# A change to a kernel

A Trainium2 kernel in raw Bass. Each change is traced through the code before it is run; then its result is given, and at the end why.

## The inputs

From the reference program:

~~~python
D_MODEL = 1024
BATCH = 1
SEQ = 512
DEPTH = 2
HEAD_DIM = 64
N_MEM = 256
MEM_HEADS = 4
MEM_WIDTH = MEM_HEADS * HEAD_DIM
RWKV_HEADS = 12
RWKV_WIDTH = RWKV_HEADS * HEAD_DIM
DECAY_LORA = 64
AAA_LORA = 64
GATE_LORA = 128
SHIFT_WIDTH = 3 * RWKV_WIDTH + DECAY_LORA + AAA_LORA + GATE_LORA
A_IN_WIDTH = SHIFT_WIDTH + MEM_WIDTH
A_OUT_WIDTH = RWKV_WIDTH + MEM_WIDTH
DIL_GROUPS = ((128, 1), (512, 4), (2048, 16))
DIL_HEADS_PER_GROUP = 4
DIL_HEADS = DIL_HEADS_PER_GROUP * len(DIL_GROUPS)
DIL_WIDTH = DIL_HEADS * HEAD_DIM
DIL_BLOCK = 128
B_IN_WIDTH = DIL_WIDTH + MEM_WIDTH
B_OUT_WIDTH = DIL_HEADS_PER_GROUP * HEAD_DIM + MEM_WIDTH
D_FF = 2816
CONV_WIDTH = 3
ROPE_THETA = 10000.0
RMS_EPS = 1e-6
LNX_EPS = 64e-5
NEG_INF = -1e30
N_A = DEPTH // 2
N_B = DEPTH - N_A
kernel_name = "yoco_rwkv7_dilated_memory_convffn"
~~~

The reference program's inputs, by name, type and shape:

~~~text
x: float32 [1, 512, 1024]
mem: float32 [1, 256, 1024]
attn_norm: float32 [2, 1024]
a_w_in: float32 [1, 1024, 2816]
a_mu: float32 [1, 2560]
a_w0: float32 [1, 768]
a_w2: float32 [1, 64, 768]
a_a0: float32 [1, 768]
a_a2: float32 [1, 64, 768]
a_g2: float32 [1, 128, 768]
a_k_k: float32 [1, 768]
a_k_a: float32 [1, 768]
a_r_k: float32 [1, 12, 64]
a_lnx_w: float32 [1, 768]
a_lnx_b: float32 [1, 768]
a_w_out: float32 [1, 1024, 1024]
kv_norm: float32 [1024]
kv_w: float32 [1024, 1536]
kv_k_norm: float32 [64]
b_w_in: float32 [1, 1024, 1024]
b_q_norm: float32 [1, 64]
b_w_out: float32 [1, 512, 1024]
mem_norm: float32 [2, 1024]
mem_w_kv: float32 [2, 1024, 512]
mem_q_norm: float32 [2, 64]
mem_k_norm: float32 [2, 64]
ffn_norm: float32 [2, 1024]
ffn_w_up: float32 [2, 1024, 5632]
ffn_conv_w: float32 [2, 3, 5632]
ffn_conv_b: float32 [2, 5632]
ffn_w_down: float32 [2, 2816, 1024]
~~~

## The kernel

This version passes the check below. Parts that the changes do not touch are left out, as marked.

~~~python
from contextlib import ExitStack
import numpy as np
import concourse.bass as bass
from concourse import mybir
F32 = mybir.dt.float32
F32R = mybir.dt.float32r
ALU = mybir.AluOpType
ACT = mybir.ActivationFunctionType
AX = mybir.AxisListType
P = 128
HP = P // 2
T = 512
D = 1024
KD = D // P
HD = 64
NMEM = 256
MEMH = 4
PAIRS = 6
CHUNK = 64
NCH = T // CHUNK
CP = NCH // 2
PAD = CHUNK + 1
LEVELS = 5
FF = 2816
FT = FF // P
RES = 4
SLOTS = 4
SLOTW = FT // 2 * P
TILEW = KD * P
LNX_EPS = 64e-5
# ... lines 31 to 36 stand in the diff
QK_TILES = 14
N_SPLIT = N_OUTA + SLOTS
QW = TILEW // 4
QSLOTS = 3
Q0 = 4 * N_OUTA
HALF = FT // 2
UPS = 2 * HALF
U_QM0, U_MK0, U_MK1, U_QM1, U_Q, U_K, U_END = 0, 2, 4, 6, 8, 14, 20
C_ID, C_ONE, C_BLK, C_ROT, C_TRI, C_ID64, C_SEL, C_LEV = 0, 128, 256, 384, 512, 640, 704, 708
C_RESET = C_LEV + (LEVELS + 1) * CHUNK
# ... lines 47 to 78 left out
def trunk(nc, xT, memT, consts, params, ropes, masks, w_small, w_mem, w_pairs, w_ring, outT):
    ctx = ExitStack()
    with ctx:
        def sb(name, shape):
            return ctx.enter_context(nc.sbuf_tensor(name, shape, F32))
        made = {}
        def sem(name):
            if name not in made:
                made[name] = ctx.enter_context(nc.semaphore(name))
            return made[name]
        y = sb("y", [P, KD, T])
        ring = sb("ring", [P, SLOTS, SLOTW])
# ... lines 91 to 101 left out
        with ExitStack() as rwkv_layer:
            h_lo = tensor(rwkv_layer, "h_lo", [P, KD, T], F32R)
            h_hi = tensor(rwkv_layer, "h_hi", [P, KD, T], F32R)
            q_hi = tensor(rwkv_layer, "q_hi", [P, QSLOTS, QW], F32R)
# ... lines 106 to 108 left out
        w_hi = tensor(ctx, "w_hi", [P, 2, SLOTW], F32R)
        w_lo = tensor(ctx, "w_lo", [P, 2, SLOTW], F32R)
        with ExitStack() as mlp_layer:
# ... lines 112 to 115 left out
            z_raw = tensor(mlp_layer, "z_raw", [P, 2, T])
            conv = tensor(mlp_layer, "conv", [P, 4, T])
            silu = tensor(mlp_layer, "silu", [P, 2, T])
# ... lines 119 to 152 left out
        OUT_B_ORDER = 2, 3, 0, 1
        def out_b_operand(k):
            if k < 2:
                return out_b_dil_hi[:, k, :], out_b_dil_lo[:, k, :]
            return out_b_mem_hi[:, k - 2, :], out_b_mem_lo[:, k - 2, :]
        cosT, sinT = rope[:, 0, :], rope[:, 1, :]
        ident = cst[:, C_ID:C_ID + P]
        ones = cst[:, C_ONE:C_ONE + P]
# ... lines 161 to 175 left out
        at = [0]
# ... lines 177 to 200 left out
        WA = part(2, CP, 2, HD)
        Gm = part(2, CP, 4, CHUNK)
        tri_d = part(2, CP, 2, P)
        X, XT, Y1 = part(2, CP, CHUNK), part(2, CP, CHUNK), part(2, CP, CHUNK)
        CT = part(2 * LEVELS, CP, CHUNK)
        PQ = part(2, CP, 2, HD)
        MT, Rp, S = part(NCH, HD), part(NCH, CHUNK), part(NCH, HD)
# ... lines 208 to 218 left out
        at[0] = rw_late
        hn_a = (part(2, NMEM), part(2, NMEM), part(2, NMEM))
        memx = part(KD, NMEM)
        memh = [part(KD, NMEM)]
        at[0] = rw_late + 12 * T
        qm_a, qm_sq, lora_raw = part(2, T), part(2, T), part(2, T)
        x_sq = [lora, sig_g, kx, rx, vx, aa, lora_raw[:, 0, :], lora_raw[:, 1, :]]
        memh.append(part(KD, NMEM))
        wmem = [part(KD, 2 * MEMH * HD), part(KD, 2 * MEMH * HD)]
        acc, mem_rs = part(T), part(NMEM)
        at[0] = rw_late + 27 * T
        mem_first = part(2, T)
        at[0] = rw_late + 38 * T
        mem_second = part(2, T)
        at[0] = rw_late + 35 * T
        mem_first_turned = part(2, T)
        psum = ctx.enter_context(nc.psum_tensor("bank", [P, 8, T], F32))
# ... lines 236 to 242 stand in the diff
        mem_turned = [a.rearrange("p t (h u) -> p t h u", u=P) for a in (mem_first_turned, y[:, 4:6, :])]
        def mem_scale(l, i):
# ... lines 245 to 252 left out
        landed = [sem(f"landed{i}") for i in range(SLOTS)]
        used = sem("ring_used")
# ... lines 255 to 261 stand in the diff
        def blocks(a, v, odd):
            return a.rearrange("p (n w b) -> p n w b", w=2, b=2 << v)[:, :, odd, :]
        def flat2(a):
            return a.rearrange("p a b c -> p (a b c)")
        def tokens(c, p):
            return slice(2 * c * CHUNK + p * CHUNK, 2 * c * CHUNK + (p + 1) * CHUNK)
        def head(hh):
            return slice(HD * hh, HD * hh + HD)
# ... lines 270 to 273 left out
        def stats(k, p, b=None):
            at = 16 + 4 * k + 2 * p
            return stat[:, at:at + 2] if b is None else stat[:, at + b:at + b + 1]
# ... lines 277 to 303 left out
        def _(sp):
            sp.dma_start(par[:, :], params).then_inc(sem("tables_in"), 16)
            sp.dma_start(cst[:, 0:C_BLK], consts[:, 0:C_BLK]).then_inc(sem("tables_in"), 16)
            sp.dma_start(y[:, 0:4, :], xT[:, 0:4, :]).then_inc(sem("x_in"), 16)
            def ring_tile(n, i, wide=False):
                w = SLOTW if wide else TILEW
                sp.dma_start(ring[:, i, 0:w], w_ring[bass.ds(n, 1), :, 0:w].rearrange("a p w -> (a p) w"))\
                  .then_inc(landed[i], 16)
            ring_tile(0, 0)
            sp.dma_start(y[:, 4:8, :], xT[:, 4:8, :]).then_inc(sem("x_rest_in"), 16)
            ring_tile(1, 1)
            sp.dma_start(memx, memT).then_inc(sem("mem_in"), 16)
            sp.dma_start(cst[:, C_BLK:], consts[:, C_BLK:]).then_inc(sem("mem_in"), 16)
            for n in range(2, SLOTS):
                ring_tile(n, n)
            for l in range(2):
                sp.dma_start(wmem[l], w_mem[l]).then_inc(sem(f"wmem_in{l}"), 16)
            sp.dma_start(ws, w_small[0, :, 0:P]).then_inc(sem("ws_in"), 16)
            sp.dma_start(wg, w_small[0, :, P:2 * P]).then_inc(sem("wg_in"), 16)
            sp.wait_ge(used, N_OUTA)
            for i in range(3):
                sp.dma_start(ring[:, i, 0:TILEW], w_pairs[0, i]).then_inc(sem(f"wp_in{i}"), 16)
            with sp.Fori(1, PAIRS) as j:
# ... lines 327 to 346 stand in the diff
                turns = (n1 - n0) // SLOTS
                if turns > 1:
                    with sp.Fori(0, turns) as i:
# ... lines 350 to 354 left out
            def one(n, like):
                if isinstance(n, int) and n < N_MLP0 + SLOTS:
                    sp.wait_ge(used, n - 2 * SLOTS + 1)
                else:
                    sp.wait_ge(sem("w_lo"), n - (N_SPLIT + SLOTS - 1))
# ... lines 360 to 367 left out
            sp.wait_ge(sem("x_up"), 3 * KD)
            sp.dma_start(rope[:, :, :], ropes).then_inc(sem("tables_in"), 16)
            def turn_halves(v):
                sp.wait_ge(sem("hn_sqd"), U_Q + v + 1)
                if v >= 2:
                    sp.wait_ge(sem("rope_sin"), v - 1)
# ... lines 374 to 389 left out
                sp.wait_ge(sem("x_up"), 5 * KD + m + 1)
# ... lines 391 to 393 left out
        def _(pe):
            def mm(out, lhsT, rhs, first=True, last=True):
                return nc.tensor.matmul(out, lhsT, rhs, start=first, stop=last, skip_group_check=True)
# ... lines 397 to 402 left out
            def split_product(out, n, hi, lo, kn, base=0, ready=None, between=lambda k: None, read=None):
                for k in range(kn):
# ... lines 405 to 407 left out
                    ks = slice(base + k * P, base + (k + 1) * P)
# ... lines 409 to 414 left out
            def quarter(out, j, g, first, last):
                n = g if j is None else Q0 + 12 * j + g
                w = (g if j is None else Q0 + g) % QSLOTS
                pe.wait_ge(sem("q_split"), n + 1)
                for b in range(2):
                    k, ks = 2 * (g % 4) + b, slice(b * P, (b + 1) * P)
# ... lines 421 to 423 left out
                    mm(out, q_hi[:, w, ks], h_lo[:, k, :], False, False)
                    q = mm(out, q_lo[:, w, ks], h_hi[:, k, :], False, last and b == 1)
                return q
            def quartered_tile(out, n):
                for g in range(4 * n, 4 * n + 4):
                    quarter(out, None, g, g % 4 == 0, g % 4 == 3).then_inc(used if g % 4 == 3 else sem("q_used"), 1)
            pe.wait_ge(sem("tables_in"), 32)
            def head_sums(u):
# ... lines 432 to 434 left out
                elif u >= U_QM1 + 2:
                    pe.wait_ge(sem("hn_e"), scale_count(u) - 2)
                for r in range(RES):
                    q = mm(bank[2 + u % 2][:, 2 * r:2 * r + 2], residues(squares_of(u))[:, r, :], head_sel)
# ... lines 439 to 444 stand in the diff
            q.then_inc(sem("mem_ss"), 1)
            pe.wait_ge(sem("x_acc"), KD - 1)
# ... lines 447 to 454 stand in the diff
                pe.wait_ge(sem(f"wmem_in{l}"), 16)
                for i in range(2):
                    u = (U_MK0, U_MK1)[l] + i
                    pe.wait_ge(sem("hn_sqd"), u - 1)
                    for k in range(KD):
                        pe.wait_ge(sem("memh"), l * KD + k + 1)
                        q = mm(bank[u % 2][:, 0:NMEM], wmem[l][:, k, i * P:(i + 1) * P], memh[l][:, k, :], k == 0, k == KD - 1)
                    q.then_inc(sem("mk_mm"), 1)
            def memory_values(l, i):
                for k in range(KD):
                    q = mm(bank[mem_v_banks[l][i]][:, 0:NMEM], memh[l][:, k, i * P:(i + 1) * P],
# ... lines 466 to 470 left out
            def mem_scores(l, c):
# ... lines 472 to 478 left out
                else:
                    pe.wait_ge(sem("mv_out"), 2)
# ... lines 481 to 510 left out
                    pe.wait_ge(sem("w_sig"), 1)
# ... lines 512 to 531 left out
            def w1_product(j):
                pe.wait_ge(sem("gr_ev"), 4 * j)
                pe.wait_ge(sem("tok_sb"), 3 * j - 1)
                for hh in range(2):
                    for c in range(CP):
                        for p in range(2):
                            at = (hh * CP + c) * CHUNK
                            q = mm(bank[7][head(p), at:at + CHUNK], Gm[head(p), hh, c, G_KA, :], Vtok[head(p), c, head(hh)])
                q.then_inc(sem("w1_mm"), 1)
            def inverse_y(j, v, post):
                pe.wait_ge(sem("ct"), LEVELS * j + (v + 1 - LEVELS))
                if v == 0:
# ... lines 544 to 562 stand in the diff
                            o = bank[5][head(p), at:at + CHUNK // 2].rearrange("p (n b) -> p n b", b=2 << v)
                            if v < LEVELS - 1:
                                q = mm(o, XT[head(p), hh, c, :], blocks(Y1[head(p), hh, c, :], v, 0))
                            else:
                                q = mm(o, Y1[head(p), hh, c, :], blocks(XT[head(p), hh, c, :], v, 1))
                q.then_inc(sem("dx_mm"), 1)
            def pq_product(j):
                pe.wait_ge(sem("dx_add"), LEVELS * j)
                pe.wait_ge(sem("w1_sb"), j)
                pe.wait_ge(sem("tok_sb"), 3 * j)
                for hh in range(2):
                    for c in range(CP):
                        for p in range(2):
                            q = mm(bank[4 + hh][head(p), c * P:(c + 1) * P], XT[head(p), hh, c, :],
                                   WA[head(p), hh, c, :, :].rearrange("p a d -> p (a d)"))
                    q.then_inc(sem("pq_mm"), 1)
            def gram(j, half):
# ... lines 580 to 584 left out
                else:
                    pe.wait_ge(sem("gr_ev"), 4 * j + 2)
                for c in range(2 * half, 2 * half + 2):
                    for i, f in enumerate((Kf, Bf)):
                        for p in range(2):
                            for hh in range(2):
                                at = (c % 2) * 2 * P + i * P
                                q = mm(bank[2 + hh][head(p), at:at + P], f[head(hh), 2 * c + p, :],
                                       AR[head(hh), :, 2 * c + p, :])
                q.then_inc(sem("gr_mm"), 1)
# ... lines 595 to 627 left out
                q.then_inc(sem("yi_mm"), 1)
# ... lines 629 to 636 left out
            def outputs_state(j, c):
                if c == 1:
                    pe.wait_ge(sem("rp_sb"), j)
                    pe.wait_ge(sem("yi_mm"), j)
# ... lines 641 to 653 left out
            def pieces(a):
                return lambda c: flat(a)[:, c * P:(c + 1) * P]
            def y_to_features(j):
                pe.wait_ge(sem("yn"), j - 1)
                for c in range(CP):
                    q = nc.tensor.transpose(bank[6][:, c * P:(c + 1) * P], yc[:, c, :, :].rearrange("p h d -> p (h d)"), ident)
                q.then_inc(sem("yt_mm"), 1)
            def step(j, front, back, post, fill):
                if front:
# ... lines 663 to 666 left out
                    for i in range(2):
                        mm(bank[i][:, :], ws[head(i), :], lora[head(i), :]).then_inc(sem("lora_mm"), 1)
# ... lines 669 to 680 stand in the diff
                        pe.wait_ge(sem("a_sig"), j + 1)
# ... lines 682 to 691 stand in the diff
                        if post:
                            pe.wait_ge(sem("y_ln"), j - 1)
                        mm(bank[6][:, :], wg, sig_g).then_inc(sem("g_mm"), 1)
                        pe.wait_ge(sem("rk"), j)
                        pe.wait_ge(sem("w1_sb"), j)
# ... lines 697 to 699 left out
                if front:
                    gram(j, 0)
                if back:
                    if front:
# ... lines 704 to 709 left out
                for c in range(1, NCH):
# ... lines 711 to 722 left out
                    if front and c == 4:
                        to_tokens(j, 0, pieces(Bf), "bf", j + 1, "tok_sb", 3 * j + 1)
                    if front and c == 5:
                        to_tokens(j, 1, pieces(AR[:, 0, :, :]), "ar", 2 * j + 2, "tok_sb", 3 * j + 2)
                    if not front:
# ... lines 728 to 730 left out
            def quarters(j):
                def one(g):
                    t, b = g // 4, KRV_BANKS[g // 4]
                    if g == 8:
                        pe.wait_ge(sem("shifted"), 3 * j + 3)
                    quarter(bank[b][:, :], j, g, g % 4 == 0, g % 4 == 3)\
# ... lines 737 to 742 stand in the diff
                if g in (2, 5, 8, 10):
                    mem_outputs(0, (g - 1) // 3)
                if g in (0, 2, 5, 8):
# ... lines 746 to 752 stand in the diff
                step(j, True, True, True, quarters(j))
            ready_k = [k for k in range(KD) if k not in (PAIRS - 2, PAIRS - 1)]
            todo = [(m, k) for m in (2, 3, 0, 1) for k in ready_k]
            def early(i):
# ... lines 757 to 759 left out
                if k == 0:
                    pe.wait_ge(landed[m], 16 * ((N_OUTA + m) // SLOTS + 1))
                    if m == 0:
                        pe.wait_ge(sem("rp_sb"), PAIRS)
                mm(bank[m][:, :], ring[:, m, k * P:(k + 1) * P], y[:, k, :], k == 0, False)
            pe.wait_ge(sem("y_out"), PAIRS - 2)
            pe.wait_ge(sem("gr_ev"), 4 * PAIRS)
# ... lines 767 to 769 left out
            def split_ready(n):
                pe.wait_ge(sem("w_lo"), n - (N_SPLIT - 1))
            def out_slices(m, ks, last):
                n = N_OUTA + m
                split_ready(n)
                for i, k in enumerate(ks):
                    pe.wait_ge(sem("y_split"), early_slices.index(k) + 1 if k in early_slices else KD)
# ... lines 777 to 798 left out
                pe.wait_ge(sem("xsq"), KD * (q + 2))
                mm(bank[7][:, :], ones, y[:, KD - 1, :], False, True).then_inc(sem("x_ss"), 1)
            def mlp(l, h_at):
                for half in range(2):
                    up, down = mlp_tiles(l, half)
                    g0 = FT * l + HALF * half
# ... lines 805 to 818 left out
                    with pe.Fori(0, 2) as i:
                        for b in range(SLOTS):
                            split_ready(SLOTS * i + (down + b))
                            pe.wait_ge(sem("x_up"), SLOTS * i + (KD * e + b - 1))
                            for k in range(HALF):
                                if b == 0:
                                    pe.wait_ge(sem("z"), g0 + k + 1)
                                ks = slice(k * P, (k + 1) * P)
# ... lines 827 to 835 left out
                pe.wait_ge(sem("xsq"), 3 * KD)
# ... lines 837 to 860 left out
                    pe.wait_ge(sem("da_sm"), 2 * n)
# ... lines 862 to 871 left out
            for s in range(20):
# ... lines 873 to 900 left out
                q.then_inc(used, 1)
            values_to_tokens(5)
            def weights(n):
# ... lines 904 to 910 left out
                for b, qs in ((0, range(0, 4)), (0, range(4, 6)), (1, range(4, 6)), (1, range(0, 4))):
                    for q in qs:
                        at = weight_block(b, q)
# ... lines 914 to 917 left out
            def outputs(n):
# ... lines 919 to 925 left out
                for q in range(6):
                    for b in range(2):
                        s = 2 * i + b + (4 * (q - 3) if q >= RES else 0)
                        at = weight_block(b, q)
                        m = mm(bank[7][head(b), 0:P], vtok[:, q if q < RES else r, s * HD:(s + 1) * HD],
# ... lines 931 to 957 stand in the diff
            def root(out, in_, count, eps):
                return nc.scalar.activation(out, in_, ACT.Sqrt, bias=eps, scale=1.0 / count)
            def copy(out, in_):
                return nc.scalar.activation(out, in_, ACT.Copy)
            act.wait_ge(sem("tables_in"), 32)
# ... lines 963 to 981 stand in the diff
            def stream_root(e):
# ... lines 983 to 988 stand in the diff
            def head_out(u):
                raw, sq, _, n = heads_of(u)
# ... lines 991 to 993 left out
                copy(raw, bank[u % 2][:, 0:n])
                nc.scalar.activation(sq, bank[u % 2][:, 0:n], ACT.Square).then_inc(sem("hn_sqd"), 1)
# ... lines 996 to 1009 left out
            copy(lora[HD:P], kx[HD:P]).then_inc(sem("lora_in"), 1)
            nc.scalar.activation(sig_g, rx, ACT.Sigmoid).then_inc(sem("lora_in"), 1)
            def memory_value(l, i):
                act.wait_ge(sem("mv_mm"), 2 * l + i + 1)
                copy(mem_v[:, l, i, :], bank[mem_v_banks[l][i]][:, 0:NMEM]).then_inc(sem("mv_out"), 1)
            for i in range(2):
                head_out(U_MK0 + i)
            for k in range(KD):
                act.wait_ge(sem("x_norm"), k + 3)
                copy(h_hi[:, k, :], y[:, k, :]).then_inc(sem("in_hi"), 1)
# ... lines 1020 to 1039 left out
            def mem_turned_out(l, c):
# ... lines 1041 to 1044 left out
                for t in range(2):
                    act.wait_ge(sem("ma_tr"), 2 * g + t + 1)
                    copy(mem_turned[l][:, t, :, :], bank[b + t][:, :].rearrange("p (h u) -> p h u", u=P)).then_inc(sem("ma_pt"), 1)
            def mem_output(l, c):
                g = RES * l + c
                act.wait_ge(sem("ma_o"), g + 1)
                for i in range(2):
                    q = copy(mem_result(l, i, c), bank[mem_banks[l][2]][:, i * P:(i + 1) * P])
                q.then_inc(sem("ma_y"), 1)
            for i in range(2):
                mem_exps(0, i)
                memory_value(1, i)
# ... lines 1057 to 1064 stand in the diff
                    act.wait_ge(sem("fs"), j)
                else:
# ... lines 1067 to 1072 left out
            def step(j, front, back, post):
                if front:
                    act.wait_ge(sem("lora_mm"), 2 * j + 1)
                    if back:
                        act.wait_ge(sem("cc"), j)
                    nc.scalar.activation(lw[:, :, 1:], bchunks(bank[0][:, :]), ACT.Sigmoid, bias=pcol(j, PW0))\
                        .then_inc(sem("w_sig"), 1)
                    act.wait_ge(sem("lora_mm"), 2 * j + 2)
# ... lines 1081 to 1084 left out
                        mem_turned_out(0, 0)
                        mem_exps(0, 2)
# ... lines 1087 to 1095 stand in the diff
                        act.wait_ge(sem("k2"), j)
                    nc.scalar.activation(fa, aa, ACT.Identity, scale=pcol(j, KAP), bias=dcol(j, KAP)).then_inc(sem("fa"), 1)
# ... lines 1098 to 1101 left out
                        act.wait_ge(sem("fs"), j)
                    nc.scalar.activation(e_pos, cc, ACT.Exp, scale=DECAY)
# ... lines 1104 to 1109 stand in the diff
                if front:
                    act.wait_ge(sem("krv_mm"), 3 * j + 1)
# ... lines 1112 to 1120 left out
                if front:
# ... lines 1122 to 1126 left out
                    nc.scalar.activation(sc1, kkr, ACT.Square).then_inc(sem("kk_sq"), 1)
# ... lines 1128 to 1136 left out
                if back:
# ... lines 1138 to 1140 left out
                    copy(gate, bank[6][:, :]).then_inc(sem("g_sb"), 1)
                if front:
                    act.wait_ge(sem("krv_mm"), 3 * j + 2)
# ... lines 1144 to 1151 left out
                    act.wait_ge(sem("krv_mm"), 3 * j + 3)
# ... lines 1153 to 1196 left out
                copy(w_hi[:, n % 2, 0:w], weights_of(n, w)).then_inc(sem("w_hi"), 1)
# ... lines 1198 to 1211 left out
                        act.wait_ge(sem("x_up"), KD * e + m + 1)
                        gained_high(G_ATTN1, m)
                        nc.scalar.activation(residues(y[:, m, :]), by_residue(x[:, m, :]), ACT.Square).then_inc(sem("xsq"), 1)
# ... lines 1215 to 1217 left out
                        act.wait_ge(sem("x_up"), KD * e + m + 1)
                        gained_high((G_FFN0, G_FFN1)[e // 3], m, in_hi)
                        nc.scalar.activation(y[:, m, :], x[:, m, :], ACT.Square).then_inc(sem("xsq"), 1)
# ... lines 1221 to 1228 left out
            def mlp(l):
                for half in range(2):
                    up, down = mlp_tiles(l, half)
                    g0 = FT * l + HALF * half
# ... lines 1233 to 1245 left out
                        nc.scalar.activation(silu[:, b, :], conv[:, 2 * b, :], ACT.Silu).then_inc(sem("silu"), 1)
                        act.wait_ge(sem("z_raw"), p + (g0 + 1))
# ... lines 1248 to 1258 left out
                copy(w_hi[:, n % 2, 0:w], ring[:, i, 0:w]).then_inc(sem("w_hi"), 1)
            mlp(0)
            act.wait_ge(sem("sq_sum"), 2 * (KD - 2))
            def heads_raw(u):
                act.wait_ge(used, N_QM1 + u - U_QM1 + 1)
# ... lines 1264 to 1270 left out
                src = by_residue(bank[u % 2][:, :])
                nc.scalar.activation(dst, src, ACT.Identity, scale=gain)
                nc.scalar.activation(residues(squares_of(u)), src, ACT.Square).then_inc(sem("hn_sqd"), 1)
            def values_raw(i):
                act.wait_ge(used, N_V + i + 1)
# ... lines 1276 to 1280 left out
                copy(residues(b_raw[:, i % 2, :]), by_residue(bank[4 + i % 2][:, :])).then_inc(sem("v_raw"), 1)
            def operand_high(k):
                copy(out_b_operand(k)[0], y[:, k, :]).then_inc(sem("in_hi"), 1)
            def exps(n):
                p = n % 2
                act.wait_ge(sem("da_nb"), n + 1)
                for b in range(2):
                    nc.scalar.activation(sm[n % 3][:, b, :], sm[n % 3][:, b, :], ACT.Exp, bias=stats(1, p, b), scale=HD ** -0.5,
                                         accum_out=stats(2, p, b)).then_inc(sem("da_exp"), 1)
            for s in range(20):
                if s == 1:
# ... lines 1292 to 1310 stand in the diff
                    mem_exps(1, v)
                if 1 <= v <= RES:
                    mem_turned_out(1, v - 1)
                if v < 0:
                    heads_raw(unit(s))
                else:
# ... lines 1317 to 1323 stand in the diff
                        operand_high(k)
            def weights(n):
# ... lines 1326 to 1328 left out
                for b, at in ((0, 0), (1, 8 * P)):
                    act.wait_ge(sem("da_tr"), 3 * n + (1, 3)[b])
                    copy(pT[:, p, at:at + T], bank[(4, 6)[b]][:, :]).then_inc(sem("da_pt"), 1)
            def output(n):
                r, i, _ = step_of(n)
                act.wait_ge(sem("da_o"), 2 * n + 2)
                copy(by_residue(y[:, i, :])[:, r, :], bank[7][:, 0:P]).then_inc(sem("da_y"), 1)
# ... lines 1336 to 1348 left out
        def _(dve):
# ... lines 1350 to 1369 left out
                dve.wait_ge(sem("w_hi"), n - (N_SPLIT - 1))
# ... lines 1371 to 1387 left out
                dve.wait_ge(sem("xsq"), k + 1)
                if k > 1:
                    dve.wait_ge(sem("x_acc"), k - 1)
                V.tensor_tensor(acc, x_sq[0] if k == 1 else acc, x_sq[k], ALU.add).then_inc(sem("x_acc"), 1)
# ... lines 1392 to 1480 left out
                    dve.wait_ge(sem("w_sig"), j + 1)
# ... lines 1482 to 1571 left out
                        dve.wait_ge(sem("yi_mm"), j)
# ... lines 1573 to 1578 left out
                            dve.wait_ge(sem("gr_mm"), 2 * j + (half + 1))
                            V.tensor_tensor(flat2(Gm[:, hh, 2 * half:2 * half + 2, :, :]), bank[2 + hh][:, :],
                                            flat2(tri_d[:, hh, 2 * half:2 * half + 2, :, :]), ALU.mult).then_inc(sem("gr_ev"), 1)
# ... lines 1582 to 1593 left out
                        dve.wait_ge(sem("out_half"), m // 2 + 1)
# ... lines 1595 to 1597 left out
                        dve.wait_ge(sem("x_up"), KD * (e - 1) + m + 1)
                    elif m == 0:
                        dve.wait_ge(sem("x_in"), 32)
                    V.tensor_tensor(x[:, m, :], bank[out_bank(e, m)][:, :], x[:, m, :], ALU.add).then_inc(sem("x_up"), 1)
# ... lines 1602 to 1613 left out
            dve.wait_ge(sem("y_split"), len(early_slices))
# ... lines 1615 to 1619 left out
            def mlp(l, in_at):
                for half in range(2):
                    up, down = mlp_tiles(l, half)
                    g0 = FT * l + HALF * half
                    def up_pair(p, q):
                        b = (g0 + q) % 2
                        for s in range(2):
                            c, u = conv[:, 2 * b + s, :], up_raw[:, 2 * b + s, :]
# ... lines 1628 to 1630 left out
                            dve.wait_ge(used, 2 * p + (up + s + 1))
# ... lines 1632 to 1634 left out
                            for lag in (1, 2):
                                if lag == 1:
                                    dve.wait_ge(sem("conv_own"), 2 * p + (2 * g0 + s + 1))
                                else:
                                    dve.wait_ge(sem("conv_one"), 2 * p + (2 * g0 + s + 1))
                                V.scalar_tensor_tensor(out=c[:, lag:T], in0=u[:, 0:T - lag],
# ... lines 1641 to 1646 stand in the diff
                    residual(down, 3 * l + 1 + half, 1)
            mlp(0, 2 * KD)
# ... lines 1649 to 1690 left out
                                       mask[:, r, :], 1.0, -3e38, ALU.add, ALU.max, stats(0, p, b)).then_inc(sem("da_sm"), 1)
            def softmax_bound(n):
                p = n % 2
                dve.wait_ge(sem("da_sm"), 2 * n + 2)
# ... lines 1695 to 1749 left out
            dve.wait_ge(sem("w_lo"), N_OUTB + 2 - N_SPLIT)
            operand_low(2)
            operand_low(3)
            residual(N_OUTB, 3, 0.5)
            mlp(1, 0)
        @block.gpsimd
        def _(pool):
            G = nc.gpsimd
# ... lines 1758 to 1774 stand in the diff
                    pool.wait_ge(sem("krv_mm"), 3 * j)
                elif (g - QSLOTS) % 4 == 3:
                    pool.wait_ge(sem("krv_mm"), 3 * j + (g - QSLOTS) // 4 + 1)
                else:
                    o = g - QSLOTS
# ... lines 1780 to 1787 stand in the diff
                split_quarter(None, g)
            for k in range(KD):
                pool.wait_ge(sem("in_hi"), KD + k + 1)
                G.tensor_tensor(h_lo[:, k, :], y[:, k, :], h_hi[:, k, :].bitcast(F32), ALU.subtract).then_inc(sem("h_ready"), 1)
            G.memset(flat(lw)[:, 0:NCH * PAD:PAD], 0.0).then_inc(sem("zeroed"), 1)
            for g in range(QSLOTS):
                split_quarter(0, g)
            pool.wait_ge(sem("mv_mm"), 4)
            G.tensor_copy(tri_d[:, :, :, 0, :], tri.unsqueeze(1).unsqueeze(1).to_broadcast([P, 2, CP, P]))
            def every(a):
                return a.unsqueeze(1).unsqueeze(1).to_broadcast([P, 2, CP, CHUNK])
            def step(j, front, back, post):
                if front:
                    for g in range(QSLOTS) if back else ():
                        split_quarter(j, g)
                if back:
# ... lines 1804 to 1808 left out
                    pool.wait_ge(sem("gr_ev"), 4 * j)
                    if post:
                        pool.wait_ge(sem("pq_mm"), 2 * j - 2)
                    G.tensor_tensor(XT, Gm[:, :, :, G_BA, :], every(level(0)), ALU.mult).then_inc(sem("xt_in"), 1)
                    pool.wait_ge(sem("xt_in"), 2 * j - 1)
                    G.tensor_tensor(XT, XT, every(ident64), ALU.add).then_inc(sem("xt_in"), 1)
# ... lines 1815 to 1835 left out
                if front:
# ... lines 1837 to 1840 left out
                    G.tensor_tensor(bb, kkr, aa, ALU.mult).then_inc(sem("bb"), 1)
# ... lines 1842 to 1844 left out
                if front:
                    pool.wait_ge(sem("d2"), 2 * j + 2)
                    if back:
                        pool.wait_ge(sem("gr_ev"), 4 * j)
# ... lines 1849 to 1857 left out
            for i, k in enumerate(early_slices):
# ... lines 1859 to 1862 left out
                G.tensor_tensor(out_high[k], y[:, k, :], ones[:, 0:1].to_broadcast([P, T]), ALU.mult).then_inc(sem("q_high"), 1)
                pool.wait_ge(sem("q_high"), Q0 + 12 * PAIRS + i + 1)
                G.tensor_tensor(out_low[k], y[:, k, :], out_high[k].bitcast(F32), ALU.subtract).then_inc(sem("y_split"), 1)
            def sum_squares(q):
                for m in range(1, KD - 1):
                    pool.wait_ge(sem("xsq"), KD * (q + 1) + m + 1)
                    if m > 1:
                        pool.wait_ge(sem("sq_sum"), (KD - 2) * q + m - 1)
                    G.tensor_tensor(y[:, 0, :], y[:, 0, :], y[:, m, :], ALU.add).then_inc(sem("sq_sum"), 1)
            def mlp(l):
# ... lines 1873 to 1878 stand in the diff
                        if not isinstance(p, int) or g0 + p >= 2:
                            pool.wait_ge(sem("z"), p + (g0 - 1))
                        G.tensor_tensor(z_raw[:, b, :], silu[:, b, :], conv[:, 2 * b + 1, :], ALU.mult).then_inc(sem("z_raw"), 1)
# ... lines 1882 to 1885 left out
            pool.wait_ge(sem("w_lo"), N_QM1 + 2 - N_SPLIT)
            for s in range(20):
                u = unit(s)
                if U_Q <= u < U_END:
# ... lines 1890 to 1894 left out
                    G.tensor_tensor(t1[:, u % 2, :], b_raw[:, u % 2, :], cosT, ALU.mult).then_inc(sem("rope_cos"), 1)
                n = N_QM1 + s + 2
                w = width(n)
                pool.wait_ge(sem("w_hi"), n - (N_SPLIT - 1))
                G.tensor_tensor(w_lo[:, n % 2, 0:w], ring[:, n % SLOTS, 0:w], w_hi[:, n % 2, 0:w].bitcast(F32),
                                ALU.subtract).then_inc(sem("w_lo"), 1)
# ... lines 1901 to 2013 left out
~~~

## The check

Each version is built for the chip and then run in the instruction-level simulator with its race detector on. The run must end, and the outputs must be finite and agree with the reference within bounds. A version can fail by a data race, a semaphore race, a deadlock, NaN or inf, wrong values, a read of memory that it has not written, or a refusal by the build. The simulator fills memory that was never written with NaN and refuses most reads of bytes that still belong to an earlier tile.

## Change 1, to the kernel above

~~~diff
--- before.py
+++ after.py
@@ -31,6 +31,7 @@
 RMS_EPS = 1e-6
 DECAY = -float(np.exp(-0.5))
 KRV_BANKS = 2, 3, 2
+Y_BANKS = 4, 0
 NPAR = 10
 MUK, MUR, MUV, PW0, PA0, KKP, KAP, RKP, LNW, LNB = range(NPAR)
 N_QM0, N_LORA, N_OUTA, N_MLP0, N_QM1, N_Q, N_K, N_V, N_OUTB, N_MLP1, N_END = 0, 2, 4, 12, 72, 74, 80, 86, 92, 96, 156
@@ -236,7 +237,7 @@
         bank = [psum[:, i, :] for i in range(8)]
         mem_q = qm_a, qm_b
         mem_banks = (4, 6, 0), (0, 2, 7)
-        mem_v_banks = (4, 5), (0, 1)
+        mem_v_banks = (4, 5), (0, 3)
         def mem_slots(l, c):
             a = (mem_second if c % 2 else mem_first) if l == 0 else y[:, 0:2, :] if c % 2 else y[:, 6:8, :]
             return a.rearrange("p a (h t) -> p (a h) t", t=NMEM)
@@ -255,7 +256,7 @@
         def flat(a):
             return a.rearrange("p a b -> p (a b)")
         def out_bank(e, m):
-            return (0, 1, 2, 3, 7, 4, 5, 6)[m] if e == 0 else 4 + m % 2
+            return (0, 1, 2, 3, 7, 4, 5, 6)[m] if e == 0 else m if e == 3 else 4 + m % 2
         def weights_of(n, w):
             return out_raw[n - N_SPLIT] if isinstance(n, int) and n < N_MLP0 else ring[:, n % SLOTS, 0:w]
         early_slices = (6, 7, 0, 1, 2, 3, 4)
@@ -327,20 +328,28 @@
                 sp.wait_ge(sem("lora_mm"), 2 * j)
                 sp.dma_start(ws, w_small[bass.ds(j, 1), :, 0:P].rearrange("a p m -> (a p) m")).then_inc(sem("ws_in"), 16)
                 for i in range(3):
-                    sp.wait_ge(sem("krv_mm"), 3 * j + (i - 2))
+                    if i < 2:
+                        sp.wait_ge(sem("krv_mm"), 3 * j + (i - 2))
+                    else:
+                        sp.wait_ge(sem("lora_mm"), 2 * j + 2)
                     sp.dma_start(ring[:, i, 0:TILEW],
                                  w_pairs[bass.ds(j, 1), i, :, :].rearrange("a p w -> (a p) w"))\
                       .then_inc(sem(f"wp_in{i}"), 16)
                 sp.wait_ge(sem("g_mm"), j)
                 sp.dma_start(wg, w_small[bass.ds(j, 1), :, P:2 * P].rearrange("a p m -> (a p) m")).then_inc(sem("wg_in"), 16)
             for n in range(N_OUTA, N_OUTA + SLOTS):
-                sp.wait_ge(sem("krv_mm"), 3 * (PAIRS - 1) + min(n - N_OUTA, 2) + 1)
+                if n < N_OUTA + 2:
+                    sp.wait_ge(sem("krv_mm"), 3 * (PAIRS - 1) + n - N_OUTA + 1)
+                else:
+                    sp.wait_ge(sem("krv_mm"), 3 * PAIRS)
+                    sp.wait_ge(sem("yi_mm"), PAIRS - 1)
                 ring_tile(n, n % SLOTS)
-            sp.dma_start(x[:, :, :], xT).then_inc(sem("x_in"), 16)
             sp.wait_ge(sem("rk"), PAIRS)
             sp.wait_ge(sem("tok_mm"), 4 * PAIRS)
             for i in range(3):
                 sp.dma_start(out_raw[i], w_ring[N_SPLIT + i, :, 0:TILEW]).then_inc(sem(f"wp_in{i}"), 16)
+            sp.wait_ge(sem("w1_sb"), PAIRS)
+            sp.dma_start(x[:, :, :], xT).then_inc(sem("x_in"), 16)
             sp.wait_ge(sem("yi_mm"), PAIRS)
             sp.dma_start(out_raw[3], w_ring[N_SPLIT + 3, :, 0:TILEW]).then_inc(sem("ws_in"), 16)
             def stream(n0, n1):
@@ -439,6 +448,7 @@
                 q.then_inc(sem("hn_ss"), 1)
             for i in range(2):
                 quartered_tile(bank[i][:, :], N_QM0 + i)
+            quartered_tile(bank[4][:, :], N_LORA)
             for k in range(KD):
                 pe.wait_ge(sem("msq"), k + 1)
                 q = mm(bank[6][:, 0:NMEM], ones, memh[0][:, k, :], k == 0, k == KD - 1)
@@ -447,8 +457,7 @@
             for c in range(RES):
                 mm(bank[3][:, 2 * c:2 * c + 2], acc[:, c * P:(c + 1) * P], ones[:, 0:2])
             mm(bank[7][:, :], ones, acc).then_inc(sem("x_ss"), 1)
-            for i in range(2):
-                quartered_tile(bank[4 + i][:, :], N_LORA + i)
+            quartered_tile(bank[5][:, :], N_LORA + 1)
             for i in range(2):
                 head_sums(U_QM0 + i)
             def memory_keys(l):
@@ -544,19 +553,21 @@
                     pe.wait_ge(sem("x_one"), j)
                     if post:
                         pe.wait_ge(sem("yc"), j - 1)
+                    if j < PAIRS:
+                        pe.wait_ge(sem("w_sig"), j + 1)
                 else:
                     pe.wait_ge(sem("dx_add"), LEVELS * j + (v - LEVELS))
                 for hh in range(2):
                     for c in range(CP):
                         for p in range(2):
                             at = (hh * CP + c) * CHUNK
-                            q = mm(bank[4][head(p), at:at + CHUNK], CT[head(p), v * 2 + hh, c, :], X[head(p), hh, c, :])
-                q.then_inc(sem("cx_mm"), 1)
+                            q = mm(bank[Y_BANKS[hh]][head(p), at:at + CHUNK], CT[head(p), v * 2 + hh, c, :], X[head(p), hh, c, :])
+                    q.then_inc(sem("cx_mm"), 1)
             def inverse_d(j, v):
-                pe.wait_ge(sem("y1_sb"), LEVELS * j + (v + 1 - LEVELS))
                 if v:
                     pe.wait_ge(sem("xt_tr"), (LEVELS - 1) * j + (v + 1 - LEVELS))
                 for hh in range(2):
+                    pe.wait_ge(sem("y1_sb"), 2 * (LEVELS * j + (v + 1 - LEVELS)) + hh - 1)
                     for c in range(CP):
                         for p in range(2):
                             at = (hh * CP + c) * CHUNK // 2
@@ -669,12 +680,15 @@
                 if back:
                     if post:
                         pe.wait_ge(sem("s_up"), (NCH - 1) * j - (NCH - 1))
-                    w1_product(j)
+                    pe.wait_ge(sem("gr_ev"), 4 * j)
                 fill(0)
                 fill(1)
+                if back:
+                    w1_product(j)
                 for v in range(LEVELS):
                     if back:
                         inverse_y(j, v, post)
+                        inverse_d(j, v)
                     fill(2 + 2 * v)
                     if v == 2 and front:
                         pe.wait_ge(sem("kk_sq"), j + 1)
@@ -682,10 +696,8 @@
                         for c in range(CP):
                             q = mm(bank[1][:, 2 * c:2 * c + 2], sc1[:, c * P:(c + 1) * P], head_sel)
                         q.then_inc(sem("kkss_mm"), 1)
-                    if back:
-                        inverse_d(j, v)
                     fill(3 + 2 * v)
-                    if v == int(front) and post:
+                    if v == 1 and post:
                         y_to_features(j)
                     if v == 2 and back:
                         pe.wait_ge(sem("wg_in"), 16 * j)
@@ -737,6 +749,8 @@
                         .then_inc(sem("krv_mm" if g % 4 == 3 else "q_used"), 1)
                 return one
             def first_quarters(g):
+                if g == 4:
+                    pe.wait_ge(sem("mv_out"), 4)
                 quarters(0)(g)
                 if g in (0, 3):
                     mem_scores(0, 2 + g // 3)
@@ -746,7 +760,7 @@
                     mem_turn(0, (g + 1) // 3)
             pe.wait_ge(sem("lora_in"), 3)
             pe.wait_ge(sem("h_ready"), 2 * KD)
-            pe.wait_ge(sem("mv_out"), 4)
+            pe.wait_ge(sem("mv_out"), 3)
             step(0, True, False, False, first_quarters)
             step(1, True, True, False, quarters(1))
             for j in range(2, PAIRS):
@@ -931,27 +945,40 @@
                                pT[:, p, at:at + P], q == 0, q == 5)
                         if q == 5:
                             m.then_inc(sem("da_o"), 1)
+            def out_b_slice(m, i):
+                n, b, k = N_OUTB + m // 2, m % 2, OUT_B_ORDER[i]
+                ks = slice((4 * b + k) * P, (4 * b + k + 1) * P)
+                high, low = out_b_operand(k)
+                o = bank[out_bank(3, m)][:, :]
+                mm(o, w_hi[:, n % 2, ks], high, i == 0, False)
+                mm(o, w_hi[:, n % 2, ks], low, False, False)
+                return mm(o, w_lo[:, n % 2, ks], high, False, i == 3)
+            def out_b_memory(m):
+                split_ready(N_OUTB + m // 2)
+                for i in range(2):
+                    if m == 0:
+                        pe.wait_ge(sem("y_split"), KD + i + 1)
+                    out_b_slice(m, i)
             for n in range(2 * RES):
                 if n + 2 < 2 * RES:
                     scores(n + 2)
                 weights(n)
+                if n >= 2 * RES - 2:
+                    pe.wait_ge(sem("da_sm"), 2 * 2 * RES)
+                    out_b_memory(n - 2 * RES + 2)
                 if n:
                     outputs(n - 1)
+            for m in range(2, 4):
+                out_b_memory(m)
             outputs(2 * RES - 1)
             for m in range(KD):
-                n, b = N_OUTB + m // 2, m % 2
+                n = N_OUTB + m // 2
                 split_ready(n)
-                pe.wait_ge(sem("x_up"), KD * 3 + m - 1)
-                for i, k in enumerate(OUT_B_ORDER):
+                for i in range(2 if m < 4 else 0, 4):
                     if m == 0:
                         pe.wait_ge(sem("y_split"), KD + i + 1)
-                    ks = slice((4 * b + k) * P, (4 * b + k + 1) * P)
-                    high, low = out_b_operand(k)
-                    o = bank[out_bank(3, m)][:, :]
-                    mm(o, w_hi[:, n % 2, ks], high, i == 0, False)
-                    mm(o, w_hi[:, n % 2, ks], low, False, False)
-                    q = mm(o, w_lo[:, n % 2, ks], high, False, i == 3)
-                q.then_inc(used if b else sem("out_half"), 1)
+                    q = out_b_slice(m, i)
+                q.then_inc(used if m % 2 else sem("out_half"), 1)
             mlp(1, 5 * KD)
         @block.scalar
         def _(act):
@@ -963,19 +990,39 @@
             act.wait_ge(sem("derived"), 3)
             nc.scalar.activation(derived[:, PAIRS * NPAR:PAIRS * NPAR + 2], par[:, MU_WA:MU_WA + 2], ACT.Identity,
                                  scale=-1.0, bias=ones[:, 0:1]).then_inc(sem("derived"), 1)
-            for k in range(KD):
+            def input_high(k):
                 act.wait_ge(sem("x_in" if k < 4 else "x_rest_in"), 16)
                 nc.scalar.activation(h_hi[:, k, :], y[:, k, :], ACT.Identity, scale=col(G_ATTN0 + k)).then_inc(sem("in_hi"), 1)
-            for k in range(KD):
-                nc.scalar.activation(x_sq[k], y[:, k, :], ACT.Square).then_inc(sem("xsq"), 1)
-            act.wait_ge(sem("mem_in"), 32)
-            for k in range(KD):
-                nc.scalar.activation(memh[0][:, k, :], memx[:, k, :], ACT.Square).then_inc(sem("msq"), 1)
-            act.wait_ge(sem("x_acc"), KD - 1)
-            for i in range(2):
+            def weights_high(g):
+                if g % 4 == 0:
+                    act.wait_ge(landed[g // 4], 16)
+                o = g - QSLOTS
+                if o >= 0 and o % 4 == 3:
+                    act.wait_ge(used, o // 4 + 1)
+                elif o >= 0:
+                    act.wait_ge(sem("q_used"), 3 * (o // 4) + o % 4 + 1)
+                copy(q_hi[:, g % QSLOTS, :], ring[:, g // 4, (g % 4) * QW:(g % 4 + 1) * QW]).then_inc(sem("q_high"), 1)
+            def query_out(i):
                 act.wait_ge(used, N_QM0 + i + 1)
                 nc.scalar.activation(qm_a[:, i, :], bank[i][:, :], ACT.Identity, scale=col(G_MQ0))
                 nc.scalar.activation(qm_sq[:, i, :], bank[i][:, :], ACT.Square).then_inc(sem("hn_sqd"), 1)
+            for g in range(4):
+                input_high(2 * g)
+                weights_high(g)
+                input_high(2 * g + 1)
+            for g in range(4, 8):
+                weights_high(g)
+                for k in range(2 * g - 8, 2 * g - 6):
+                    nc.scalar.activation(x_sq[k], y[:, k, :], ACT.Square).then_inc(sem("xsq"), 1)
+            query_out(0)
+            act.wait_ge(sem("mem_in"), 32)
+            for k in range(KD):
+                if k % 4 == 0:
+                    weights_high(8 + k // 4)
+                nc.scalar.activation(memh[0][:, k, :], memx[:, k, :], ACT.Square).then_inc(sem("msq"), 1)
+            query_out(1)
+            for g in range(10, 15):
+                weights_high(g)
             act.wait_ge(sem("derived"), 2)
             act.wait_ge(sem("mem_ss"), 1)
             root(mem_rs, bank[6][:, 0:NMEM], D, rms_eps).then_inc(sem("mem_sd"), 1)
@@ -983,6 +1030,7 @@
                 act.wait_ge(sem("x_ss"), e + 1)
                 root(rstd[:, :], bank[7][:, :], D, rms_eps).then_inc(sem("x_sd"), 1)
             stream_root(0)
+            weights_high(15)
             def token_root(u):
                 act.wait_ge(sem("hn_e"), scale_count(u))
                 nc.scalar.activation(tok_stat(u), tok_stat(u), ACT.Sqrt).then_inc(sem("hn_sd"), 1)
@@ -1057,8 +1105,9 @@
             def bchunks(a):
                 return a.rearrange("p (c t) -> p c t", t=CHUNK)
             def inverse_y(j, v):
-                act.wait_ge(sem("cx_mm"), LEVELS * j + (v + 1 - LEVELS))
-                copy(flat2(Y1), bank[4][:, :]).then_inc(sem("y1_sb"), 1)
+                for hh in range(2):
+                    act.wait_ge(sem("cx_mm"), 2 * (LEVELS * j + (v + 1 - LEVELS)) + hh - 1)
+                    copy(flat(Y1[:, hh, :, :]), bank[Y_BANKS[hh]][:, hh * CP * CHUNK:(hh + 1) * CP * CHUNK]).then_inc(sem("y1_sb"), 1)
             def state(j, c):
                 if c == 1:
                     act.wait_ge(sem("n_mm"), j)
@@ -1087,9 +1136,6 @@
                 if post:
                     act.wait_ge(sem("yc"), j - 1)
                     nc.scalar.activation(flat2(ysq), flat2(yc), ACT.Square).then_inc(sem("y_sq"), 1)
-                if back:
-                    act.wait_ge(sem("w1_mm"), j)
-                    copy(WA[:, :, :, 0, :], bank[7][:, :].rearrange("p (h c d) -> p h c d", h=2, d=HD)).then_inc(sem("w1_sb"), 1)
                 if front:
                     act.wait_ge(sem("a_sig"), j + 1)
                     if back:
@@ -1104,6 +1150,8 @@
                     nc.scalar.activation(e_neg, cc, ACT.Exp, scale=-DECAY).then_inc(sem("e_neg"), 1)
                 if back:
                     inverse_y(j, 0)
+                    act.wait_ge(sem("w1_mm"), j)
+                    copy(WA[:, :, :, 0, :], bank[7][:, :].rearrange("p (h c d) -> p h c d", h=2, d=HD)).then_inc(sem("w1_sb"), 1)
                 if post:
                     act.wait_ge(sem("y_sum"), 2 * j - 2)
                     root(ysd, ysd, HD, lnx_eps).then_inc(sem("y_sd"), 1)
@@ -1292,19 +1340,21 @@
                     act.wait_ge(sem("x_eps"), 2)
                     root(tok_rstd, bank[7][:, 0:8], D, rms_eps).then_inc(sem("x_sd"), 1)
                 if s == 7:
-                    for k in range(3):
+                    for k in range(6):
                         act.wait_ge(sem("b_read"), k + 1)
                         gained_high(G_KV, k)
                 if 0 <= s - 1 < QK_TILES:
                     token_root(unit(s - 1))
                 if s == 7:
-                    for k in range(3, KD):
+                    for k in range(6, KD):
                         if k < KD - 1:
                             act.wait_ge(sem("b_read"), k + 1)
                         else:
                             act.wait_ge(used, N_QM1 + 8)
                         gained_high(G_KV, k)
                 v = s - QK_TILES
+                if v == 5:
+                    exps(0)
                 if v >= 2:
                     mem_output(1, v - 2)
                 if 0 <= v < RES:
@@ -1317,7 +1367,6 @@
                     values_raw(v)
                 split(N_QM1 + s + 2)
                 if v == 5:
-                    exps(0)
                     act.wait_ge(sem("ma_y"), 2 * RES)
                     act.wait_ge(sem("v_mm2"), 6)
                     for k in range(2, 4):
@@ -1641,6 +1690,10 @@
                                                        scalar=tap(l, 2 * p + (2 * HALF * half + s), 2 - lag), in1=c[:, lag:T],
                                                        op0=ALU.mult, op1=ALU.add)\
                                     .then_inc(sem("conv_one" if lag == 1 else ("conv_gate", "conv_done")[s]), 1)
+                        if q == HALF - 1:
+                            dve.wait_ge(sem("silu"), p + (g0 + 1))
+                            dve.wait_ge(sem("conv_done"), p + (g0 + 1))
+                            V.tensor_tensor(z_raw[:, b, :], silu[:, b, :], conv[:, 2 * b + 1, :], ALU.mult).then_inc(sem("z_raw"), 1)
                         dve.wait_ge(sem("z_hi"), p + (g0 + 1))
                         lower(z_lo[:, bass.ds(p, 1), :], z_raw[:, b, :].unsqueeze(1), z_hi[:, bass.ds(p, 1), :], "z")
                     mlp_pairs(dve, up_pair)
@@ -1758,17 +1811,10 @@
             def split_quarter(j, g):
                 t = g // 4
                 w = (g if j is None else Q0 + g) % QSLOTS
-                if g % 4 == 0:
-                    if j is None:
-                        pool.wait_ge(landed[t], 16)
-                    else:
-                        pool.wait_ge(sem(f"wp_in{t}"), 16 * (j + 1))
+                if g % 4 == 0 and j is not None:
+                    pool.wait_ge(sem(f"wp_in{t}"), 16 * (j + 1))
                 if j is None:
-                    o = g - QSLOTS
-                    if o >= 0 and o % 4 == 3:
-                        pool.wait_ge(used, o // 4 + 1)
-                    elif o >= 0:
-                        pool.wait_ge(sem("q_used"), 3 * (o // 4) + o % 4 + 1)
+                    pass
                 elif g == QSLOTS - 1 and j == 0:
                     pool.wait_ge(used, N_OUTA)
                 elif g == QSLOTS - 1:
@@ -1780,8 +1826,9 @@
                     pool.wait_ge(sem("q_used"), 9 * j + (3 * N_OUTA + 3 * (o // 4) + o % 4 + 1))
                 src = ring[:, t, (g % 4) * QW:(g % 4 + 1) * QW]
                 n = g if j is None else Q0 + 12 * j + g
-                G.tensor_tensor(q_hi[:, w, :], src, ones[:, 0:1].to_broadcast([P, QW]), ALU.mult)\
-                    .then_inc(sem("q_high"), 1)
+                if j is not None:
+                    G.tensor_tensor(q_hi[:, w, :], src, ones[:, 0:1].to_broadcast([P, QW]), ALU.mult)\
+                        .then_inc(sem("q_high"), 1)
                 pool.wait_ge(sem("q_high"), n + 1)
                 G.tensor_tensor(q_lo[:, w, :], src, q_hi[:, w, :].bitcast(F32), ALU.subtract).then_inc(sem("q_split"), 1)
             for g in range(Q0):
@@ -1873,6 +1920,8 @@
                 for half in range(2):
                     g0 = FT * l + HALF * half
                     def up_pair(p, q):
+                        if q == HALF - 1:
+                            return
                         b = (g0 + q) % 2
                         pool.wait_ge(sem("silu"), p + (g0 + 1))
                         pool.wait_ge(sem("conv_done"), p + (g0 + 1))
~~~

### Trace

1. Hunks in order.
- Constants: `Y_BANKS = 4, 0`; `mem_v_banks[1]` becomes (0, 3); `out_bank(3, m)` becomes m, banks 0 to 7.
- SP: `wp_in2` waits `lora_mm`; ring tiles 6 and 7 also wait `yi_mm`; the `x` load moves behind `w1_sb`.
- PE: first lora tile (bank 4) moves up; `inverse_y` is split over two banks, `cx_mm` doubled; `w1_product` follows two fills; `inverse_d` precedes the fills; `mv_out` 4 becomes 3 with a later 4; out_b is split into memory and dilated halves.
- ACT: `q_hi` for the first 16 quarters; `y1_sb` doubled; `w1_sb` copy later; `gained_high` and `exps(0)` earlier.
- DVE and Pool: the last `z_raw` of each half moves to DVE; Pool loses the first `q_hi` writes.

2. Does ACT wait on itself through `q_high`? g=3 gives o=0, `q_used` 1, quarter 0, which uses k=0,1; ACT has written k up to 6. g=6 waits `used` 1, quarter 3 with k=6,7, all written by then. g=8 waits `q_used` 5; g=11 waits 7, quarter 8, in the moved tile ahead of the `msq` matmuls; g=14 waits `used` 3. g=15 waits `q_used` 10, quarter 12, which PE issues after `x_ss`; ACT has passed `mem_ss` and `stream_root(0)` by then. No cycle in these lines.

3. Is `q_lo` still protected without Pool's `q_used` wait? Pool waits `q_high` n+1, and ACT raised that only after the `used` or `q_used` wait for the same slot. Pool's own increments start at count 17, after it has waited for 16, so the two incrementers are ordered. The output dtype is F32R through `copy`, as `h_hi` is already written.

4. Removed `x_acc` wait before `qm_a`: `qm_a`, `qm_sq` and `lora_raw` are consecutive `part` calls, so they are disjoint from the last two `x_sq`; the addresses of `lora` to `aa` are left out. The later write of `lora` still follows `x_ss`, itself after `x_acc` KD-1.

5. `inverse_y` counts. j=1, v=0: `cx_mm` waits are 2·1−1=1 and 2; `y1_sb` likewise. j=1, v=4: 9 and 10. j=6, v=4: 59 and 60. hh=1 writes columns 256 to 511 of bank 0, and ACT reads `hh * CP * CHUNK` = 256 onward of bank 0. Bank 0 holds the lora product until `w_sig` j+1, which PE now waits for. The next lora write follows PE's wait for the last `y1_sb`.

6. Order of `inverse_d` before fills: for v=0 ACT's `inverse_y(j, 0)` precedes its `krv_mm` 3j+1 wait, so no fill is needed. For v=2, `inverse_d` now precedes the `kkss_mm` matmuls; whether ACT reaches its third Y1 copy before waiting for anything from `kkss_mm` is in lines left out. `w1_sb` is produced after `inverse_y(j, 0)`, and PE first needs it in v=2, so that move is harmless.

7. Bank 3 for memory values: the krv quarter in bank 3 starts at g=4, which now waits `mv_out` 4. Bank 0's reader is count 3, ahead of lora's write to bank 0. ACT's copy for count 4 precedes its `step(0)`, so the late wait can be met.

8. SP: `lora_mm` 2j+2 is PE work after all quarters of step j−1; PE matmuls finish in program order, and each quarter waited Pool's split, so ring slot 2 has been read. Tile 2 of pair j is first needed at fill 8, after that lora. `x` is consumed behind `x_in` 32, so loading it later only delays.

9. Two engines now raise `z_raw`. Can DVE's q=10 satisfy ACT's wait for q=9? DVE first waits `silu` g0+11, and ACT issues that silu after its `z_raw` wait of the earlier pair, in the printed order. DVE's own wait for `z_hi` of q=8 came with the earlier `lower`, so ACT's read of slot b is done. Pool skips exactly q=10.

10. Early out_b. At n=6 PE waits `da_sm` 16; scores(7) was issued at n=5, so this can arrive. It then waits `y_split` KD+1, raised by DVE's `operand_low(0)`, which stands in its loop of eight steps. DVE's loop of eight steps is left out; the score matmuls it needs are all issued. Split tile 93 comes from s=19. `exps(0)` moving ahead of `mem_output(1, 3)` depends on where PE issues `scores(0)`, also left out.

11. Banks of the out_b results. m=0 to 3 use banks 0 to 3, free after `da_sm` 16. m=4 to 6 follow the waits `y_split` KD+3 and KD+4, behind the attention outputs. m=7 writes bank 7, whose previous reader is ACT's `output`; the same `y_split` waits cover that copy. The removed `x_up` wait was for the two alternating banks, so the writes inside the loop need no replacement.

12. Who writes these banks next? DVE reads bank 7 last, in the add for m=7, raising `x_up` 32. The square-sum of the feature norm also goes to bank 7: `mm(bank[7][:, :], ones, y[:, KD - 1, :], False, True)` comes after `xsq` KD·(q+2). It is the closing half of a group with start false, so an opening matmul stands before it. Pool's `sum_squares` folds m=1 to 6 into `y[:, 0, :]`, leaving KD−1 out, so the opener can go as soon as `sq_sum` is complete.

13. Follow that for e=3. `sq_sum` for m=6 needs `xsq` of m=6, which needs `x_up` of m=6. None of it involves m=7. DVE's read of bank 7 for m=7 is its next add, so an opener guarded only by `sq_sum` starts bank 7 while that read is unordered. For e=0 the table is `(0, 1, 2, 3, 7, 4, 5, 6)`: bank 7 goes to m=4, which `sq_sum` covers, and m=7 to bank 6. Before the change e=3 used banks 4 and 5, clear of bank 7. The Trainium skill's PSUM page makes a TensorE write beside a VectorE read of one bank and quadrant a collision, with no arbitration. The opener's own wait is left out, so an `x_up` wait there would close it.

14. Weighing: the counts of the inversion, the quarter split and `z_raw` close. The remaining doubts are ACT's position of the third Y1 copy (a possible hang) and bank 7 for m=7. The second has printed evidence: the split group, the sum without m=7, and the e=0 order that the new mapping drops. The forecast is a race between PE's opening square-sum matmul and DVE's last out_b add, with a pass possible if an unseen wait orders them.

Verdict before the run: it fails with a data race (chance of passing: 42 in 100).

### Result

The version passed the check. It also gave the right result on a Trainium2 chip.

## Why change 1 passed

A near version failed with a data race:

~~~text
PsumBankConflict: PSUM bank conflict (core 0): PE WRITE(bank) and the earlier DVE READ(bank) both use PSUM bank 2, partitions 0-31, and nothing orders them: the earlier instruction is DVE instruction #104 and engine PE is only synchronized with DVE instructions through #103.
Prior Instruction I-9677 : DVE TensorTensor wait:S[gr_mm]>=2 out=[dt.float32@arena_set+15648:[[26320, 128], [1, 512]]] in=[dt.float32@bank_set+1024:[[4096, 128], [1, 512]], dt.float32@arena_set+17696:[[26320, 128], [1, 512]]] op=AluOpType.mult  update:S[gr_ev]++1
[cut]
~~~

From that version to this one:

~~~diff
--- before.py
+++ after.py
@@ -681,4 +681,5 @@
                     if post:
                         pe.wait_ge(sem("s_up"), (NCH - 1) * j - (NCH - 1))
+                    pe.wait_ge(sem("gr_ev"), 4 * j)
                 fill(0)
                 fill(1)
~~~

The place that could most easily break is the move of `w1_product(j)` behind `fill(0)` and `fill(1)`. Its first line, `pe.wait_ge(sem("gr_ev"), 4 * j)`, used to stand ahead of the fills and protected them. With `KRV_BANKS = 2, 3, 2`, quarters 0 and 1 write bank 2, which DVE reads for the gram product through `bank[2 + hh]`. The change puts the same wait explicitly before `fill(0)`, so all four gram reads of the pair are done.

The near version differs only by that line. Its message names a PE write of bank 2 against DVE #104, which waits `gr_mm` >= 2 (j = 0, half = 1) and raises `gr_ev`. The printed part does not name the PE instruction. The missing line bears only on `fill(0)` and `fill(1)`, since `w1_product(j)` makes the same wait after them, and the read belongs to pair 0, so the write is quarter 0 or 1 in `step(1, True, True, False, quarters(1))`, where `post` is false and the `s_up` wait is skipped. The `q_split` wait does not help: Pool splits the first `QSLOTS` quarters before its own `gr_ev` wait.

The rule that decides the case, no unordered TensorE write beside a VectorE read of one bank and quadrant, comes from the PSUM skill page and the message. The version also gave the right result on the chip.

The trace in hindsight. No step visited the moved wait. Step 1 recorded `w1_product` following two fills but not the added `pe.wait_ge(sem("gr_ev"), 4 * j)`, and step 6, on the W1 product, judged only where `w1_sb` is first needed. Putting `KRV_BANKS` beside `bank[2 + hh]` would have shown both the danger and the line that closes it.

Step 13 went wrong. It built a race on the `bank[7]` square sum by assuming an opening matmul "guarded only by `sq_sum`". No printed line gives that guard. The last sentence of step 12 had prepared it: that the opener can go as soon as `sq_sum` is complete is an inference about a line left out. The step itself said that an `x_up` wait there would close it, yet step 14 ranked the suspicion first. The printed lines prove only that the closing matmul waits `xsq`, so they leave no established fault. The passing version has no such race in the simulator's run, and the chip's result was right. The possible hang in step 6 did not occur either.

To carry over. When a matmul group moves behind other PE work, check whether the wait inside it also protected the PSUM banks which that other work writes, and look for a line that keeps the wait in its old place.
